# A change to a kernel

A Trainium2 kernel in Tile. Each change is traced through the code before it is run; then its result is given, and at the end why.

## The inputs

From the reference program:

~~~python
D_MODEL = 1024
BATCH = 1
SEQ = 512
DEPTH = 1
DEC_BATCH = 1
DEC_SEQ = 512
PAST_LEN = 128
MIX_WIDTH = D_MODEL
ATTN_HEAD_DIM = 64
ATTN_WIDTH = MIX_WIDTH // 2
ATTN_HEADS = ATTN_WIDTH // ATTN_HEAD_DIM
ATTN_KV_HEADS = 2
ATTN_GROUP = ATTN_HEADS // ATTN_KV_HEADS
KV_WIDTH = ATTN_KV_HEADS * ATTN_HEAD_DIM
WINDOW = 128
BLOCK = 128
RET_WIDTH = MIX_WIDTH - ATTN_WIDTH
RET_HEAD_DIM = 128
RET_HEADS = RET_WIDTH // RET_HEAD_DIM
RET_CHUNK = 128
D_FF = 4 * D_MODEL
N_MOD = 6
EPS = 1e-6
NEG_INF = -1e30
IN_SIZES = (ATTN_WIDTH, KV_WIDTH, KV_WIDTH, RET_WIDTH, RET_WIDTH, RET_WIDTH, RET_WIDTH)
IN_WIDTH = sum(IN_SIZES)
IN_OFFSETS = tuple(int(o) for o in np.cumsum(IN_SIZES)[:-1])
kernel_name = "hymba_swa_retention_adaln_encoder"
_drawn_inputs = setup_inputs
def setup_inputs(seed: int = 0) -> dict:
    key = jax.random.key(seed)
    ks = jax.random.split(key, 16)
    f32 = jnp.float32
    base_decay = jnp.log(jnp.exp2(5.0 + jnp.arange(RET_HEADS, dtype=f32)) - 1.0)
    return {
        "x_prompt": jax.random.normal(ks[0], (BATCH, SEQ, D_MODEL), f32),
        "x_sample": jax.random.normal(ks[1], (DEC_BATCH, DEC_SEQ, D_MODEL), f32),
        "c_prompt": jax.random.normal(ks[2], (BATCH, D_MODEL), f32),
        "c_sample": jax.random.normal(ks[3], (DEC_BATCH, D_MODEL), f32),
        "w_ada": jax.random.normal(ks[4], (DEPTH, D_MODEL, N_MOD * D_MODEL), f32) * 0.02,
        "b_ada": jax.random.normal(ks[5], (DEPTH, N_MOD * D_MODEL), f32) * 0.01,
        "norm1_g": 1.0 + 0.02 * jax.random.normal(ks[6], (DEPTH, D_MODEL), f32),
        "w_in": jax.random.normal(ks[7], (DEPTH, D_MODEL, IN_WIDTH), f32) * D_MODEL ** -0.5,
        "attn_sink": 0.5 * jax.random.normal(ks[8], (DEPTH, ATTN_HEADS), f32),
        "ret_decay_fwd": base_decay[None] + 0.1 * jax.random.normal(ks[9], (DEPTH, RET_HEADS), f32),
        "ret_decay_bwd": base_decay[None] + 0.1 * jax.random.normal(ks[10], (DEPTH, RET_HEADS), f32),
        "w_out": jax.random.normal(ks[11], (DEPTH, MIX_WIDTH, D_MODEL), f32) * MIX_WIDTH ** -0.5,
        "norm2_g": 1.0 + 0.02 * jax.random.normal(ks[12], (DEPTH, D_MODEL), f32),
        "w_mlp1": jax.random.normal(ks[13], (DEPTH, D_MODEL, D_FF), f32) * D_MODEL ** -0.5,
        "w_mlp2": jax.random.normal(ks[14], (DEPTH, D_FF, D_MODEL), f32) * D_FF ** -0.5,
        "final_g": 1.0 + 0.02 * jax.random.normal(ks[15], (D_MODEL,), f32),
    }
def setup_inputs(seed=0):
    import zlib
    import numpy as np
    out = dict(_drawn_inputs(seed))
    spreads = {}
    factors = {'b_ada': 3.116, 'norm1_g': 6.945, 'attn_sink': 8.0, 'norm2_g': 4.995, 'final_g': 2.829}
    for name, (base, spread) in spreads.items():
        noise = np.random.default_rng([zlib.crc32(name.encode()), seed]).standard_normal(out[name].shape)
        drawn = base * np.exp(spread * noise) if base else spread * noise
        out[name] = __import__('jax').numpy.asarray(drawn.astype(out[name].dtype))
    for name, factor in factors.items():
        out[name] = (out[name] * factor).astype(out[name].dtype)
    return out
~~~

## The kernel

This version passes the check below. Parts that the changes do not touch are left out, as marked.

~~~python
import math
from contextlib import ExitStack
import concourse.bass as bass
import concourse.tile as tile
from concourse import mybir
from concourse.masks import make_identity
from concourse._compat import with_exitstack
F32 = mybir.dt.float32
F32R = mybir.dt.float32r
BF16 = mybir.dt.bfloat16
AF = mybir.ActivationFunctionType
ALU = mybir.AluOpType
P = 128
NB = 2
S = 512
D = 1024
KC = D // P
NT = S // P
EPS = 1e-6
FF = 4096
AH, AHD = 8, 64
RH, RHD = 4, 128
MASKED = 1e34
N_R4 = 32
@with_exitstack
def trunk_kernel(ctx, tc, x0, x1, c0, c1, w_ada, b_ada, norm1_g, w_in, attn_sink, decay_f, decay_b,
# ... lines 27 to 32 left out
    const = ctx.enter_context(tc.tile_pool(name="const", bufs=1))
    front = ExitStack()
    work = front.enter_context(tc.tile_pool(name="work", bufs=1))
    banks_open = ExitStack()
    psum = banks_open.enter_context(tc.tile_pool(name="psum", bufs=1, space=bass.MemoryType.PSUM))
    mixer = ExitStack()
    mwork = mixer.enter_context(tc.tile_pool(name="mwork", bufs=1))
    x2s = tc.dram_tile((NB * S, D), F32, name="x2s")
    gates = tc.dram_tile((2 * NB, D), F32, name="gates")
    def mm_bank(name):
        return psum.tile([P, 512], F32, tag="mm", name=name, bufs=3)
    def aux_bank(name):
        return psum.tile([P, 512], F32, tag="aux", name=name, bufs=5)
    def r4(name, dtype=F32R):
        return work.tile([P, 2, 512], dtype, tag="r4", name=name, bufs=N_R4)
    def r4f(name):
        return r4(name, F32).rearrange("p a n -> p (a n)")
    def f2(name, dtype=F32):
        return work.tile([P, 512], dtype, tag="f2", name=name, bufs=8)
    def junk(name):
        return work.tile([P, 1024], BF16, tag="f2", name=name, bufs=8)
    def small(shape, name, tag="small", bufs=24):
        return work.tile(shape, F32, tag=tag, name=name, bufs=bufs)
    def f(ap):
        return ap.bitcast(F32)
    spare_ws = object()
    in_order = tc.keep_in_program_order
    def pin(start):
        before = {}
        for i in list(nc.cur_bb.bb.instructions)[start:]:
            if i.engine in before:
                tc.add_manual_dep(i, before[i.engine].name, mybir.DependencyInfo(
                    mybir.DependencyClass.NoSync, mybir.DependencyReason.DATA), reason="order")
            before[i.engine] = i
    def raw_unit(src, name, spare=False):
        t = r4f(f"raw_{name}") if spare else work.tile([P, 1024], F32, tag="raw", name=f"raw_{name}", bufs=3)
        n = src.shape[1] * src.shape[2]
        nc.sync.dma_start(t[:, :n].rearrange("p (a n) -> p a n", n=src.shape[2]), src)
        return t
    def split_high(t, name, pool=None):
        if pool is spare_ws:
            w = [r4(f"w{s}_{name}").rearrange("p a n -> p (a n)") for s in "hl"]
        else:
            w = [(pool or work).tile([P, 1024], F32R, tag="ws", name=f"w{s}_{name}", bufs=4) for s in "hl"]
        nc.scalar.copy(w[0], t)
        return w
    def split_unit(src, name, lo_engine, pool=None):
        t = raw_unit(src, name)
        w = split_high(t, name, pool)
        lo_engine.tensor_sub(w[1], t, f(w[0]))
        return [x.rearrange("p (a n) -> p a n", n=src.shape[2]) for x in w]
    kept = {}
    def keep_unit(key, w):
        d = kept[key] = tc.dram_tile((P, 2, 1024), F32, name=f"kept_{key}")
        for s in range(2):
            nc.sync.dma_start(d[:, s, :], f(w[s]).rearrange("p a n -> p (a n)"))
    def kept_unit(key, name, n, lows=None):
        w = []
        for s in range(2):
            pool, tag, bufs = ((work, "ws", 4), lows or (work, "raw", 3))[s]
            t = pool.tile([P, 1024], F32R, tag=tag, name=f"w{'hl'[s]}_{name}", bufs=bufs)
            nc.sync.dma_start(f(t), kept[key][:, s, :])
            w.append(t.rearrange("p (a n) -> p a n", n=n))
        return w
    def cols_unit(wt, k0, nk, col, n):
        return wt[k0 * P:(k0 + nk) * P, col:col + n].rearrange("(k p) n -> p k n", p=P)
    def mm3(ps, lhs, rhs, start, stop):
        nc.tensor.matmul(ps, lhs[0], rhs[0], start=start, stop=False)
        nc.tensor.matmul(ps, lhs[0], rhs[1], start=False, stop=False)
        nc.tensor.matmul(ps, lhs[1], rhs[0], start=False, stop=stop)
    ident = const.tile([P, P], F32, name="ident")
    make_identity(nc, ident)
    ones_r = const.tile([P, P], F32R, name="ones_r")
    ones_f = f2("ones_f")
    nc.vector.memset(ones_f[:, :P], 1.0)
    nc.vector.tensor_copy(ones_r, ones_f[:, :P])
    pairing = const.tile([4, 2], F32, name="pairing")
    nc.vector.tensor_tensor(pairing, ident[:4, 0:2], ident[:4, 2:4], ALU.add)
    neghalf = const.tile([P, 4], F32, name="neghalf")
    nc.vector.memset(neghalf, -0.5)
    def load_x_tile(b, t):
        xt = r4f(f"x_{b}_{t}")
        in_order(nc.sync.dma_start(xt, xin[b][t * P:(t + 1) * P, :]))
        return xt
    xt0 = [load_x_tile(0, t) for t in range(2)]
    rows = const.tile([80, P], F32, name="rows")
    for r0, src in ((0, c0[0]), (8, c1[0]), (16, norm1_g[0]), (24, norm2_g[0]), (32, b_ada)):
        n = src.shape[0] // P
        in_order(nc.sync.dma_start(rows[r0:r0 + n, :], src.rearrange("(r p) -> r p", p=P)))
    dec = const.tile([P, 2, RH], F32, name="dec")
    nc.gpsimd.dma_start(dec[:, 0, :], decay_f.broadcast_to([P, RH]))
    nc.gpsimd.dma_start(dec[:, 1, :], decay_b.broadcast_to([P, RH]))
    sink = const.tile([P, AH], F32, name="sink")
    nc.gpsimd.dma_start(sink, attn_sink.broadcast_to([P, AH]))
    cols = const.tile([P, 80], F32, name="cols")
    gcol = (cols[:, 16:24], cols[:, 24:32])
    bcol = cols[:, 32:80]
    cact = const.tile([P, KC, NB], F32, name="cact")
    c4 = const.tile([P, KC, 4], F32R, name="c4")
    onep = const.tile([P, KC], F32, name="onep")
    def conditioning():
# ... lines 134 to 136 left out
        th = small([P, 16], "cth")
        nc.scalar.activation(th, cols[:, 0:16], AF.Tanh, scale=0.5)
        yield
        nc.vector.scalar_tensor_tensor(cact.rearrange("p k b -> p b k"), th.rearrange("p (b k) -> p b k", b=NB), 1.0,
                                       cols[:, 0:16].rearrange("p (b k) -> p b k", b=NB), ALU.add, ALU.mult)
        nc.vector.tensor_scalar(cact, cact, 0.5, None, ALU.mult)
        yield
        nc.vector.tensor_scalar(onep, bcol[:, KC:2 * KC], 1.0, None, ALU.add)
        nc.vector.tensor_copy(c4[:, :, 0:2], cact)
        nc.vector.tensor_sub(c4[:, :, 2:4], cact, f(c4[:, :, 0:2]))
        yield
    mod_a = [const.tile([P, KC, NB], F32, name=f"mod_a{i}") for i in range(2)]
    mod_s = [const.tile([P, KC, NB], F32, name=f"mod_s{i}") for i in range(2)]
    def finish_mod(which, is_scale, k0, nk, m):
        base = (which * 3 + (1 if is_scale else 0)) * KC
        for b in range(NB):
            bc = bcol[:, base + k0:base + k0 + nk]
            if is_scale:
                dst = mod_a[which][:, k0:k0 + nk, b]
                nc.vector.scalar_tensor_tensor(dst, m[b], 1.0, bc, ALU.add, ALU.add)
                nc.vector.tensor_tensor(dst, dst, gcol[which][:, k0:k0 + nk], ALU.mult)
            else:
                nc.vector.tensor_tensor(mod_s[which][:, k0:k0 + nk, b], m[b], bc, ALU.add)
    def first_mod(is_scale, kc, m):
        if is_scale:
            nc.vector.tensor_scalar(mod_a[0][:, kc, :], m, onep[:, kc:kc + 1], gcol[0][:, kc:kc + 1], ALU.add, ALU.mult)
        else:
            nc.vector.tensor_scalar(mod_s[0][:, kc, :], m, bcol[:, kc:kc + 1], None, ALU.add)
    def ada_sums(name, ws, done, stops=(), paired=False):
        split = isinstance(ws[0], list)
        m = 4 if split else NB
        pm = aux_bank(f"pm_{name}")
        out = pm[:m, :256].rearrange("p (c n) -> p c n", c=2)
        for kk in range(KC):
            kh, k = divmod(kk, 4)
            sides = [(c4, w) for w in ws[kh]] if split else [(cact, ws[kh].rearrange("p (c k n) -> p c k n", c=2, n=P))]
            for s, (c_, w) in enumerate(sides):
                nc.tensor.matmul(out, c_[:, kk, :], w[:, :, k, :], start=(kk == 0 and s == 0),
                                 stop=(kk == KC - 1 and s == len(sides) - 1))
            if kk in stops:
                yield
        mr = small([4, 256], f"mr_{name}", tag="mr", bufs=2)
        nc.scalar.copy(mr[:m, :], pm[:m, :256])
        yield
        pt = aux_bank(f"pmt_{name}")
        for c in range(2):
            mc = mr[:m, c * P:(c + 1) * P]
            if paired:
                nc.tensor.matmul(pt[:, c * 2:c * 2 + 2], mc, pairing, start=True, stop=True)
            else:
                nc.tensor.transpose(pt[:, c * m:c * m + m], mc, ident[:m, :m])
        if split and not paired:
            m4 = small([P, 2, 4], f"m4_{name}")
            nc.vector.tensor_copy(m4.rearrange("p c s -> p (c s)"), pt[:, 0:8])
            ms = small([P, 2, 2], f"ms_{name}")
            nc.vector.tensor_tensor(ms, m4[:, :, 0:2], m4[:, :, 2:4], ALU.add)
        else:
            ms = pt[:, 0:4].rearrange("p (c b) -> p c b", c=2)
        for c in range(2):
            done(c, ms[:, c, :])
        yield
    def ada_partial(col, name, acc):
        for b in range(NB):
            acc.append(f2(f"adacc_{name}_{b}"))
        for kq in range(4):
            t = raw_unit(cols_unit(w_ada, kq * 2, 2, col, 512), f"ada2_{name}_{kq}")
            for k in range(2):
                kk = kq * 2 + k
                for b in range(NB):
                    src = t[:, k * 512:(k + 1) * 512]
                    cb = cact[:, kk, b:b + 1]
                    if kk == 0:
                        nc.scalar.activation(acc[b], src, AF.Copy, scale=cb)
                    elif b == 0:
                        nc.vector.scalar_tensor_tensor(acc[b], src, cb, acc[b], ALU.mult, ALU.add)
                    else:
                        pr = f2(f"adap_{name}_{kk}")
                        nc.scalar.activation(pr, src, AF.Copy, scale=cb)
                        nc.gpsimd.tensor_tensor(acc[b], acc[b], pr, ALU.add)
            yield
    def ada_columns(which, is_scale):
        base = which * 3 + (1 if is_scale else 0)
        for cg in range(2):
            acc = []
            yield from ada_partial(base * D + cg * 512, f"c{base}_{cg}", acc)
            yield
            m = []
            for b in range(NB):
                pt = aux_bank(f"pact_{base}_{cg}_{b}")
                for c in range(4):
                    nc.tensor.transpose(pt[:, c * P:(c + 1) * P], acc[b][:, c * P:(c + 1) * P], ident)
                mt = small([P, 4], f"mt_{base}_{cg}_{b}")
                nc.vector.tensor_reduce(mt, pt.rearrange("p (c q) -> p c q", q=P), mybir.AxisListType.X, ALU.add)
                m.append(mt)
            finish_mod(which, is_scale, cg * 4, 4, m)
    def ada_gate(which):
        base = which * 3 + 2
        for cg in range(2):
            cs = slice(cg * 512, (cg + 1) * 512)
            acc = []
            yield from ada_partial(base * D + cg * 512, f"g{base}_{cg}", acc)
            br = f2(f"br_{base}_{cg}")
            nc.sync.dma_start(br[0:1, :], b_ada[base * D + cg * 512:base * D + (cg + 1) * 512].rearrange("(o d) -> o d", o=1))
            sps = []
            for b in range(NB):
                nc.vector.tensor_tensor(acc[b][0:1, :], acc[b][0:1, :], br[0:1, :], ALU.add)
                sp = [f2(f"adsp_{base}_{cg}_{b}_{i}", F32R) for i in range(2)]
                nc.scalar.copy(sp[0], acc[b])
                nc.vector.tensor_sub(sp[1], acc[b], f(sp[0]))
                sps.append(sp)
            yield
            for b in range(NB):
                sp = sps[b]
                pg = aux_bank(f"pg_{base}_{cg}_{b}")
                nc.tensor.matmul(pg[0:2, :], ones_r[:, 0:2], sp[0], start=True, stop=False)
                nc.tensor.matmul(pg[0:2, :], ones_r[:, 0:2], sp[1], start=False, stop=True)
                nc.scalar.copy(acc[b][0:1, :], pg[0:1, :])
                nc.gpsimd.dma_start(gates[which * NB + b:which * NB + b + 1, cs], acc[b][0:1, :])
    def gate_row(which, b, cs):
        g_ = f2(f"gate_{which}_{b}_{cs.start}")
        n = cs.stop - cs.start
        tc.keep_in_program_order(
            nc.sync.dma_start(g_, gates[which * NB + b:which * NB + b + 1, cs].broadcast_to([P, n])))
        return g_
    def rms_rstd(ssq, name, engine=nc.vector):
        v = small([P, 1], f"rv_{name}")
        engine.tensor_scalar(v, ssq, 1.0 / D, EPS, ALU.mult, ALU.add)
        r = small([P, 1], f"rr_{name}")
        nc.gpsimd.tensor_tensor(r, v, neghalf[:, 0:1], ALU.pow)
        return r
    def transposed(tiles, kc, name):
        pt = aux_bank(name)
        for t in range(NT):
            nc.tensor.transpose(pt[:, t * P:(t + 1) * P], tiles[t][:, kc * P:(kc + 1) * P], ident)
        return pt
    def x_rstd(b, t, xt):
        ssq = small([P, 1], f"ssq_{b}_{t}")
        nc.scalar.activation(junk(f"jk_{b}_{t}"), xt, AF.Square, accum_out=ssq)
        return rms_rstd(ssq, f"x_{b}_{t}")
    def x_scale(xt, r):
        nc.vector.tensor_scalar(xt, xt, r, None, ALU.mult)
    def modulated(which, b, kc, src):
        dst = r4(f"h_{which}_{b}_{kc}")
        t = f2(f"hm_{which}_{b}_{kc}")
        nc.vector.tensor_scalar(t, src, mod_a[which][:, kc, b:b + 1], mod_s[which][:, kc, b:b + 1], ALU.mult, ALU.add)
        nc.scalar.copy(dst[:, 0, :], t)
        (nc.vector if kc % 2 == 0 or which == b == 0 else nc.gpsimd).tensor_sub(dst[:, 1, :], t, f(dst[:, 0, :]))
        return dst
    def split2(ps_, name):
        d = r4(name)
        nc.scalar.copy(d[:, 0, :], ps_)
        nc.vector.tensor_sub(d[:, 1, :], ps_, f(d[:, 0, :]))
        return d
    def take_k(b, bank):
        ks = []
        for g in range(2):
            k_ = r4(f"ks_{b}_{g}")
            own, oth = slice(g * 64, g * 64 + 64), slice(64 - g * 64, 128 - g * 64)
            src = bank[own, :]
            nc.scalar.copy(k_[own, 0, :], src)
            nc.scalar.copy(k_[oth, 0, :], src)
            nc.vector.tensor_sub(k_[own, 1, :], src, f(k_[own, 0, :]))
            nc.vector.tensor_sub(k_[oth, 1, :], src, f(k_[own, 0, :]))
            ks.append(k_)
        return ks
    def copied(bank, name):
        vt = f2(f"vt_{name}")
        nc.scalar.copy(vt, bank)
        return vt
    def natural(vt, name):
        pv = aux_bank(f"pvt_{name}")
        for t in range(NT):
            nc.tensor.transpose(pv[:, t * P:(t + 1) * P], vt[:, t * P:(t + 1) * P], ident)
        return pv
    def take_v(b, vt):
        pv = natural(vt, f"a{b}").rearrange("p (t g e) -> p t g e", t=NT, g=2)
        va = r4(f"va_{b}").rearrange("p a n -> p (a n)").rearrange("p (t g s e) -> p t g s e", t=NT, g=2, s=2)
        nc.scalar.copy(va[:, :, :, 0, :], pv)
        nc.vector.tensor_sub(va[:, :, :, 1, :], pv, f(va[:, :, :, 0, :]))
        return va
    def take_q(b, c, bank):
        q2 = r4(f"qs_{b}_{c}")
        for e in range(2):
            own, oth = slice(e * 64, e * 64 + 64), slice(64 - e * 64, 128 - e * 64)
            nc.scalar.copy(q2[own, e, :], bank[own, :])
            nc.vector.tensor_sub(q2[oth, e, :], bank[own, :], f(q2[own, e, :]))
        return [q2[:, 0, :], q2[:, 1, :]]
    def take_gate(name, bank):
        g_ = f2(f"rg_{name}")
        nc.scalar.activation(g_, bank, AF.Tanh, scale=0.5)
        nc.vector.scalar_tensor_tensor(g_, g_, 1.0, bank, ALU.add, ALU.mult)
        return g_
    def attn_block(b, g, i, qs, k_, a, mix):
# ... lines 330 to 335 left out
        st = [mwork.tile([P, 384], F32, tag="st", name=f"st_{nm}_{hh}", bufs=8) for hh in range(4)]
# ... lines 337 to 349 left out
        for hh in range(4):
            nc.scalar.activation(st[hh][:, :w], st[hh][:, :w], AF.Exp, bias=negm[:, hh:hh + 1], scale=0.125,
                                 accum_out=den[:, hh:hh + 1])
        nc.scalar.activation(es, es, AF.Exp)
# ... lines 354 to 356 left out
        for hh in range(4):
            if hh % 2 == 0:
                nc.scalar.activation(st[hh][:, :w], st[hh][:, :w], AF.Copy, scale=rden[:, hh:hh + 1])
            else:
                nc.vector.tensor_scalar(st[hh][:, :w], st[hh][:, :w], rden[:, hh:hh + 1], None, ALU.mult)
        yield 2
        pts = []
        for jj in range(nj):
            pt = aux_bank(f"ppt_{nm}_{jj}")
            for hh in range(4):
                nc.tensor.transpose(pt[:, hh * P:(hh + 1) * P], st[hh][:, jj * P:(jj + 1) * P], ident)
            pts.append(split2(pt, f"pt_{nm}_{jj}"))
        yield 1
        va = a["v"]
        po = aux_bank(f"po_{nm}")
        for jj in range(nj):
            for s in range(2):
                nc.tensor.matmul(po, va[:, j0 + jj, g].rearrange("p s e -> p (s e)"), pts[jj][:, s, :],
                                 start=(jj == 0 and s == 0), stop=(jj == nj - 1 and s == 1))
        tmp = f2(f"otmp_{nm}")
        nc.scalar.copy(tmp[0:64, :], po[64:128, :])
        of = mix[g][:, :, isl]
# ... lines 379 to 382 left out
    def ret_head(b, h, q_, k_, v_, sg, mix):
        nm = f"{b}_{h}"
        dtab = decay_table(b, h)
        py = aux_bank(f"py_{nm}")
        sc = [None] * NT
        def scores(sb):
            ssl = slice(sb * P, (sb + 1) * P)
            psc = aux_bank(f"prs_{nm}_{sb}")
            mm3(psc, (k_[:, 0, ssl], k_[:, 1, ssl]), (q_[:, 0, :], q_[:, 1, :]), True, True)
            sf = f2(f"rsf_{nm}_{sb}")
            o = 384 - sb * P
            nc.vector.scalar_tensor_tensor(sf, psc, RHD ** -0.5, dtab[:, o:o + 512], ALU.mult, ALU.mult)
            sc[sb] = r4(f"rsc_{nm}_{sb}")
            nc.scalar.copy(sc[sb][:, 0, :], sf)
            nc.vector.tensor_sub(sc[sb][:, 1, :], sf, f(sc[sb][:, 0, :]))
        def values(sb):
            hsl = slice(h * P, (h + 1) * P)
            mm3(py, (v_[sb][:, 0, hsl], v_[sb][:, 1, hsl]), (sc[sb][:, 0, :], sc[sb][:, 1, :]), sb == 0, sb == NT - 1)
# ... lines 401 to 404 left out
        for sb in range(NT):
# ... lines 406 to 408 left out
            if sb < NT - 1:
                yield 1
        yt = f2(f"ryt_{nm}")
        nc.scalar.copy(yt, py)
        yield 1
# ... lines 414 to 423 left out
        rs = small([P, NT], f"rrs_{nm}")
        nc.gpsimd.tensor_tensor(rs, va, neghalf[:, :NT], ALU.pow)
        yn = f2(f"ryn_{nm}")
        for t in range(NT):
            nc.vector.tensor_scalar(yn[:, t * P:(t + 1) * P], pn[:, t * P:(t + 1) * P], mv[:, t, 0:1],
# ... lines 429 to 434 left out
    sink8 = const.tile([P, AH], F32, name="sink8")
    TW = 896
    dl = mwork.tile([P, TW], F32, name="dl")
    nc.gpsimd.iota(dl, pattern=[[1, TW]], base=-384, channel_multiplier=-1, allow_small_or_imprecise_dtypes=True)
    bias_t = mwork.tile([P, AH, 384], BF16, name="bias_t")
    def masked_distance():
        nc.vector.tensor_scalar(sink8, sink, 8.0, None, ALU.mult)
        di = r4f("di")
        da, dm = di[:, :384], di[:, 384:768]
        nc.vector.scalar_tensor_tensor(da, dl[:, 256:640], -1.0, dl[:, 256:640], ALU.mult, ALU.max)
        nc.vector.tensor_scalar(dm, da, 128.5, MASKED, ALU.is_gt, ALU.mult)
        nc.vector.tensor_tensor(da, da, dm, ALU.add)
        return da
    def bias_tables(da):
        for h in range(AH):
            nc.scalar.activation(bias_t[:, h, :], da, AF.Copy, scale=-8.0 * 2.0 ** -(h + 1))
            yield
    lg = const.tile([P, 2, RH], F32, name="lg")
    nlb = const.tile([P, RH], F32, name="nlb")
    def log_decays():
# ... lines 455 to 457 left out
        z = small([P, 8], "lg_z")
        nc.scalar.activation(z, ax, AF.Exp, scale=-1.0)
        yield
        z2 = small([P, 8], "lg_z2")
# ... lines 462 to 482 left out
    def decay_table(b, h):
        if b == 1:
            dt = mwork.tile([P, TW], F32, tag="dtab", name=f"dtab_{b}_{h}", bufs=2)
# ... lines 486 to 488 left out
        dt = mwork.tile([P, TW], F32, tag="dtab", name=f"dtab_{b}_{h}", bufs=2)
# ... lines 490 to 494 left out
        return dt
    background, stages, active, extra, later = [], [], [], [], []
    clock = [0, 0.0]
    def tick_background():
        while background:
            if next(background[0], "end") != "end":
                return
            background.pop(0)
    def tick_stage(force=False):
        while stages and len(active) < 2:
            kind, start = stages.pop(0)
            active.append([start(), 0, kind])
        for a in active:
            if a[1] <= clock[0] or force:
# ... lines 509 to 515 left out
    def between(rate):
        clock[0] += 1
        for item in [x for x in later if x[0] <= clock[0]]:
            later.remove(item)
            item[1]()
        if extra:
            if next(extra[0], "end") == "end":
                extra.pop(0)
        clock[1] = min(clock[1] + rate, 3.0)
        while clock[1] >= 1.0 and tick_stage():
            clock[1] -= 1.0
    def flush():
        while later or extra or stages or active:
            clock[0] += 1
            for item in later:
                item[1]()
            later.clear()
            while extra:
                if next(extra[0], "end") == "end":
                    extra.pop(0)
            if stages or active:
                tick_stage(True)
    class Unit:
        def __init__(self, load, use, done=None, keep=None):
            self.load, self.use, self.done, self.keep = load, use, done, keep
    def run_units(units, rate, hooks={}, pace=1.0):
        due = 0.0
        nxt = units[0].load()
        for n, u in enumerate(units):
            cur, nxt = nxt, (units[n + 1].load() if n + 1 < len(units) else None)
            if u.keep is not None:
                u.keep(cur)
            for _ in u.use(cur):
                between(rate)
            due += pace
            if due > 0.999:
                due -= 1.0
                tick_background()
            if n in hooks:
                hooks[n]()
    def proj_unit(hT, col, name, done):
        key = f"in{col}"
        def load():
            if hT is hT_of[1]:
                return kept_unit(key, name, P)
            return split_unit(cols_unit(w_in, 0, KC, col, P), name, nc.gpsimd)
        def use(w):
            bank = mm_bank(f"pj_{name}")
            for k in range(KC):
                mm3(bank, (w[0][:, k, :], w[1][:, k, :]), (hT[k][:, 0, :], hT[k][:, 1, :]), k == 0, k == KC - 1)
                if k == 3:
                    yield
            done(bank)
            yield
        return Unit(load, use, done, None if hT is hT_of[1] else lambda w: keep_unit(key, w))
    mixes = [[], []]
    att = [{}, {}]
    def attn_ready(b, g):
        a = att[b]
        for i in range(NT):
            stages.append(("attention", lambda i=i: attn_block(b, g, i, a["q"][2 * g] + a["q"][2 * g + 1], a["k"][g], a, mixes[b])))
    def attn_units(hT, b):
        a = att[b]
        a["q"] = []
        def dk(bank):
            a["k"] = take_k(b, bank)
        def dv(bank):
            vt = copied(bank, f"a{b}")
            def go():
                a["v"] = take_v(b, vt)
            later.append((clock[0] + 1, go))
            mixes[b].extend(r4(f"mix_{b}_{i}", F32) for i in range(2))
        def dq(bank):
            a["q"].append(take_q(b, len(a["q"]), bank))
            if len(a["q"]) % 2 == 0:
                attn_ready(b, len(a["q"]) // 2 - 1)
        return ([proj_unit(hT, 512, f"k{b}", dk), proj_unit(hT, 640, f"v{b}", dv)]
                + [proj_unit(hT, c * P, f"q{b}_{c}", dq) for c in range(4)])
    ret_v = [[], []]
    hT_of = [[], []]
    def ret_v_units(hT, b):
        banks = []
        def unit(kq):
            key = f"rv{kq}"
            def load():
                if b == 1:
                    return kept_unit(key, f"rv{b}_{kq}", 512)
                return split_unit(cols_unit(w_in, kq * 2, 2, 1792, 512), f"rv{b}_{kq}", nc.gpsimd)
            def use(w):
                if kq == 0:
                    banks.extend((mm_bank if t < 3 else aux_bank)(f"pj_rv{b}_{t}") for t in range(NT))
                for t in range(NT):
                    tsl = slice(t * P, (t + 1) * P)
                    for k in range(2):
                        kk = kq * 2 + k
                        mm3(banks[t], (hT[kk][:, 0, tsl], hT[kk][:, 1, tsl]), (w[0][:, k, :], w[1][:, k, :]),
                            kk == 0, kk == KC - 1)
                    if kq == 3:
                        ret_v[b].append(split2(banks[t], f"rv_{b}_{t}"))
                    if t == 1:
                        yield
                yield
            return Unit(load, use, None, (lambda w: keep_unit(key, w)) if b == 0 else None)
        return [unit(kq) for kq in range(4)]
    def ret_units(hT, b, h):
        r = {}
        nm = f"{b}_{h}"
        def dq(bank):
            r["q"] = split2(bank, f"rq_{nm}")
        def dk(bank):
            r["k"] = split2(bank, f"rk_{nm}")
        def dg(bank):
            sg = take_gate(nm, bank)
            if h % 2 == 0:
                mixes[b].append(r4(f"mix_{b}_{2 + h // 2}", F32))
            stages.append(("retention", lambda: ret_head(b, h, r["q"], r["k"], ret_v[b], sg, mixes[b])))
        return [proj_unit(hT, 768 + h * P, f"rq{nm}", dq),
                proj_unit(hT, 1280 + h * P, f"rk{nm}", dk), proj_unit(hT, 2304 + h * P, f"rg{nm}", dg)]
    def out_units(b, late=None):
        mix = mixes[b]
        x2 = [None] * NT
        def x2_tile(t):
            if b == 0:
                return r4f(f"x2_{b}_{t}")
            return late.tile([P, 2, 512], F32, tag="lx", name=f"x2_{b}_{t}", bufs=4).rearrange("p a n -> p (a n)")
        ss = [small([P, 2], f"ss2_{b}_{t}", tag="ss2", bufs=8) for t in range(NT)]
        banks, gr, halves = {}, {}, {}
        def unit(hf, kq):
            hs = slice(hf * 512, (hf + 1) * 512)
            key = f"wo{hf}_{kq}"
            def load():
                if b == 1:
                    w = kept_unit(key, f"wo{b}_{hf}_{kq}", 512, (late, "ws2", 3))
                else:
                    w = split_unit(cols_unit(w_out, kq * 2, 2, hf * 512, 512), f"wo{b}_{hf}_{kq}", nc.gpsimd)
                if hf == 0:
                    ms = halves[kq] = []
                    for k in range(2):
                        m_ = r4(f"ms_{b}_{kq}_{k}")
                        nc.scalar.copy(m_[:, 0, :], mix[kq][:, k, :])
                        nc.vector.tensor_sub(m_[:, 1, :], mix[kq][:, k, :], f(m_[:, 0, :]))
                        ms.append(m_)
                if kq == 2:
                    gr[hf] = gate_row(0, b, hs)
                return w, halves[kq]
            def use(wm):
# ... lines 662 to 664 left out
                for t in range(NT):
                    tsl = slice(t * P, (t + 1) * P)
                    for k in range(2):
                        kk = kq * 2 + k
                        mm3(banks[hf][t], (ms[k][:, 0, tsl], ms[k][:, 1, tsl]), (w[0][:, k, :], w[1][:, k, :]),
                            kk == 0, kk == KC - 1)
                    if t == 1:
                        yield
                if kq == 3:
                    for t in range(NT):
                        if hf == 0:
                            x2[t] = x2_tile(t)
                            tc.keep_in_program_order(nc.sync.dma_start(x2[t], xin[b][t * P:(t + 1) * P, :]))
                        g_ = f2(f"go_{b}_{hf}_{t}")
                        nc.vector.tensor_tensor(g_, banks[hf][t], gr[hf], ALU.mult)
                        nc.vector.tensor_tensor(x2[t][:, hs], x2[t][:, hs], g_, ALU.add)
                    def squares():
                        for t in range(NT):
                            nc.scalar.activation(junk(f"jk2_{b}_{hf}_{t}")[:, :512], x2[t][:, hs], AF.Square,
                                                 accum_out=ss[t][:, hf:hf + 1])
                    if hf == 0:
                        later.append((clock[0] + 2, squares))
                    else:
                        halves["squares"] = squares
                yield
            return Unit(load, use, None, (lambda wm: keep_unit(key, wm[0])) if b == 0 else None)
        def norm2():
            halves["squares"]()
# ... lines 693 to 702 left out
            for kc in range(KC):
                if kc % 2 == 0:
                    hr.append(r4(f"hr_{b}_{kc // 2}", F32))
                pt = transposed(x2, kc, f"px2_{b}_{kc}")
                dst, a_, s_ = hr[kc // 2][:, kc % 2, :], mod_a[1][:, kc, b:b + 1], mod_s[1][:, kc, b:b + 1]
                if kc % 2 == 0:
                    nc.scalar.activation(dst, pt, AF.Identity, bias=s_, scale=a_)
                else:
                    nc.vector.tensor_scalar(dst, pt, a_, s_, ALU.mult, ALU.add)
# ... lines 712 to 715 left out
    NPAIR = FF // P // 2
    GP = 4
# ... lines 718 to 720 left out
    def half(b):
        return slice(0, 512) if b is None else slice(b * 256, (b + 1) * 256)
    def split_to(hi, lo, src):
        nc.scalar.copy(hi, src)
        nc.vector.tensor_sub(lo, src, f(hi))
    def h_combos(b):
        hr, t1 = hraw[b], [None, None]
        blocks = [[hr[2 * k + kp][:, :, j * 256:(j + 1) * 256] for k in range(2) for j in range(2)] for kp in range(2)]
        for p in range(7):
            for kp in range(2):
                b11, b12, b21, b22 = blocks[kp]
                if p == P6:
                    t1[kp] = f2(f"ht1_{b}_{kp}").rearrange("p (k n) -> p k n", k=2)
                    nc.vector.tensor_sub(t1[kp], b12, b11)
                    nc.vector.tensor_sub(b12, b22, b12)
# ... lines 736 to 743 left out
    class FirstPair:
        def __init__(self, n, late):
            self.n, self.late = n, late
            self.raw = []
            for k in range(2):
                t = work.tile([P, 1024], F32, tag="raw", name=f"raw_w1_{n}_{k}", bufs=3).rearrange("p (k n) -> p k n", n=256)
                nc.sync.dma_start(t, cols_unit(w_mlp1, 4 * k, 4, n * 256, 256))
                self.raw.append(t)
            self.left = {}
        def pair(self, name, own):
            pool, tag, bufs = (self.late, "ws2", 3) if own else (work, "ws", 4)
            return pool.tile([P, 1024], F32R, tag=tag, name=f"wc_{self.n}_{name}", bufs=bufs)
        def prep(self, p):
            r1, r2 = self.raw
            c = lambda t: t.rearrange("p (s k n) -> p s k n", s=2, n=P)
            w = lambda t: t.rearrange("p (k n) -> p k n", n=256)
            F1, F2 = slice(0, P), slice(P, 256)
            if p in (P1, P2):
                t = c(self.pair(f"a{p}", True))
                split_to(t[:, 0], t[:, 1], (r1 if p == P1 else r2)[:, :, F1])
                self.left[p] = t[:, 0], t[:, 1]
            elif p == P6:
                self.s1 = f2(f"ws1_{self.n}").rearrange("p (k n) -> p k n", n=P)
                nc.vector.tensor_tensor(self.s1, r1[:, :, F2], r2[:, :, F2], ALU.add)
                nc.vector.tensor_sub(r1[:, :, F2], r1[:, :, F1], r1[:, :, F2])
# ... lines 769 to 772 left out
                self.left[P7] = h[:, :, F2], l[:, :, F2]
            elif p == P5:
                t = c(self.pair("s1", True))
                split_to(t[:, 0], t[:, 1], self.s1)
                self.left[P5] = t[:, 0], t[:, 1]
            elif p == P4:
                nc.vector.tensor_sub(r2[:, :, F1], r2[:, :, F1], r1[:, :, F1])
                h, l = w(self.pair("s4h", False)), w(self.pair("s4l", False))
# ... lines 781 to 783 left out
        def room(self):
            n = self.n
            if n == 0:
                self.c = [f2(f"u_{n}_{i}") for i in range(4)]
            else:
                two = [self.four(f"u_{n}_{i}") for i in range(2)]
                self.c = [two[i // 2][:, i % 2, :] for i in range(4)]
        def four(self, name):
            if self.n % 2 == 0:
                return r4(name, F32)
            return self.late.tile([P, 2, 512], F32, tag="lx", name=name, bufs=4)
        def use(self, p, b=None):
# ... lines 796 to 810 left out
            src = bank[:, cs]
            relu2 = lambda t: nc.vector.scalar_tensor_tensor(t, t, 0.0, t, ALU.max, ALU.mult)
            if p == P1:
                nc.scalar.copy(c11, src)
            elif p == P2:
                nc.vector.tensor_tensor(c11, src, c11, ALU.add)
                relu2(c11)
            elif p == P6:
                nc.scalar.copy(c21, src)
            elif p == P7:
                nc.scalar.copy(c22, src)
            elif p == P5:
                nc.vector.tensor_tensor(c22, src, c22, ALU.add)
                relu2(c22)
            elif p == P4:
                nc.vector.tensor_tensor(c21, src, c21, ALU.add)
                relu2(c21)
# ... lines 828 to 830 left out
        def store(self):
            c11, c12, c21, c22 = self.c
            two = [self.four(f"s_{self.n}_{i}") for i in range(2)]
            s1, s2, s3, s4 = [two[i // 2][:, i % 2, :] for i in range(4)]
            nc.vector.tensor_tensor(s1, c12, c22, ALU.add)
            nc.vector.tensor_sub(s2, s1, c11)
            nc.vector.tensor_sub(s3, c11, c12)
            nc.vector.tensor_sub(s4, c21, s2)
            g, i = divmod(self.n, GP)
            for p, t in ((P1, c11), (P2, c21), (P4, c22), (P5, s1), (P6, s2), (P7, s3), (P3, s4)):
                nc.sync.dma_start(spill[g][p, :, i, :], t)
    xt0 += [load_x_tile(0, t) for t in range(2, NT)]
    wi, pairs = {}, {}
    def load_wi(kc):
        wi[kc] = raw_unit(cols_unit(w_in, kc, 1, 0, 768), f"wi_{kc}", spare=kc < 2)
    def load_one(kc):
        one = []
        for kh in range(2):
            t = r4f(f"raw_ada1_{kc}_{kh}")
            for s in range(2):
                in_order(nc.sync.dma_start(t[:, s * 512:(s + 1) * 512].rearrange("p (k n) -> p k n", n=P),
                                           cols_unit(w_ada, kh * 4, 4, s * D + kc * P, P)))
            one.append(t)
        return one
    def load_pair(kc):
        for s in (1, 0):
            for kh in range(2):
                pairs[kc, s, kh] = raw_unit(cols_unit(w_ada, kh * 4, 4, s * D + kc * P, 256), f"ada1_{kc}_{s}_{kh}", True)
    def high_pair(kc, s):
        for kh in range(2):
            t = pairs[kc, s, kh]
            pairs[kc, s, kh] = t, split_high(t, f"ada1_{kc}_{s}_{kh}", spare_ws if s == 0 else None)
    def low_pair(kc, s, kh, engine):
        t, w = pairs[kc, s, kh]
        engine.tensor_sub(w[1], t, f(w[0]))
        pairs[kc, s, kh] = [x.rearrange("p (k c n) -> p c k n", k=4, c=2) for x in w]
    def high_one(kc, kh):
        ones[kc][kh] = ones[kc][kh], split_high(ones[kc][kh], f"ada1_{kc}_{kh}", spare_ws)
    def low_one(kc, kh, engine):
        t, w = ones[kc][kh]
        engine.tensor_sub(w[1], t, f(w[0]))
        ones[kc][kh] = [x.rearrange("p (c k n) -> p c k n", c=2, n=P) for x in w]
    def one(kc, **kw):
        return ada_sums(f"{kc}", ones[kc], lambda c, m: first_mod(c == 1, kc, m), **kw)
    def pair(kc, s):
        return ada_sums(f"{kc}_{s}", [pairs[kc, s, kh] for kh in range(2)], lambda c, m: first_mod(s == 1, kc + c, m))
    def split_wi(kc, engine=nc.vector, low=nc.gpsimd):
        w = [r4(f"wi{s}_{kc}").rearrange("p a n -> p (a n)")[:, :768] for s in "hl"]
        if engine is nc.scalar:
            nc.scalar.copy(w[0], wi[kc][:, :768])
        else:
            nc.vector.tensor_copy(w[0], wi[kc][:, :768])
        low.tensor_sub(w[1], wi[kc][:, :768], f(w[0]))
        wi[kc] = w
    def take_xT(kc, pt):
        if kc % 2 == 0:
            pair = r4(f"xT_{kc}", F32)
            xT.extend([pair[:, 0, :], pair[:, 1, :]])
        if kc % 2 == 0:
            nc.scalar.copy(xT[kc], pt)
        else:
            nc.vector.tensor_copy(xT[kc], pt)
    def prepare(kc):
        hT[0].append(modulated(0, 0, kc, xT[kc]))
    def products(kc, c0, c1):
        w, h_ = wi[kc], hT[0][kc]
        for c in range(c0, c1):
            cs = slice(order[c] * P, (order[c] + 1) * P)
            mm3(open_banks[c], (w[0][:, cs], w[1][:, cs]), (h_[:, 0, :], h_[:, 1, :]), kc == 0, kc == KC - 1)
        if c1 == 6:
            for k in ([] if kc == 0 else [kc - 1] if kc < KC - 1 else [kc - 1, kc]):
                for s in range(2):
                    nc.scalar.dma_start(kept_first[:, :, s, k * P:(k + 1) * P],
                                        f(wi[k][s]).rearrange("p (c n) -> p c n", n=P))
# ... lines 905 to 909 left out
    for kc in range(2):
        ones.append(load_one(kc))
        load_wi(kc)
    load_pair(2)
# ... lines 914 to 917 left out
    def x_columns(t):
        for kc in range(6):
            nc.tensor.transpose(banks[kc][:, t * P:(t + 1) * P], xt0[t][:, kc * P:(kc + 1) * P], ident)
# ... lines 921 to 955 left out
    low_pair(2, 1, 0, nc.vector)
    low_pair(2, 1, 1, nc.gpsimd)
    first = attn_units(hT[0], 0)
    open_banks = [(mm_bank if c < 3 else aux_bank)(f"first_{c}") for c in range(6)]
# ... lines 960 to 968 left out
    low_pair(2, 0, 0, nc.vector)
    low_pair(2, 0, 1, nc.gpsimd)
    products(0, 2, 6)
    split_wi(2)
# ... lines 973 to 978 left out
    next(g)
    high_pair(4, 1)
    g = pair(2, 0)
    next(g)
    products(1, 1, 2)
    next(g)
    next(tables)
    prepare(2)
    low_pair(4, 1, 0, nc.vector)
    low_pair(4, 1, 1, nc.gpsimd)
    split_wi(3)
    prepare(3)
    products(1, 2, 6)
    logs = log_decays()
    for kc in range(4, KC, 2):
        high_pair(kc, 0)
        low_pair(kc, 0, 0, nc.vector)
        if kc > 4:
            next(logs)
        low_pair(kc, 0, 1, nc.gpsimd)
        products(kc - 2, 0, 3)
        g = pair(kc, 1)
        next(g)
        products(kc - 2, 3, 5)
        next(g)
        next(tables)
        split_wi(kc)
        if kc > 4:
            next(logs)
        products(kc - 2, 5, 6)
        g = pair(kc, 0)
        next(g)
        if kc + 2 < KC:
            load_pair(kc + 2)
            load_wi(kc + 2)
            load_wi(kc + 3)
            high_pair(kc + 2, 1)
        products(kc - 1, 0, 1)
        next(g)
        next(tables)
        prepare(kc)
        next(logs)
        if kc + 2 < KC:
            low_pair(kc + 2, 1, 0, nc.vector)
            low_pair(kc + 2, 1, 1, nc.gpsimd)
        split_wi(kc + 1, low=nc.gpsimd if kc == 4 else nc.vector)
        next(logs)
        prepare(kc + 1)
        next(logs)
        next(tables)
        products(kc - 1, 1, 6)
    next(tables)
    pin(start)
    products(KC - 2, 0, 6)
    for c in range(6):
        products(KC - 1, c, c + 1)
        first[c].done(open_banks[c])
    def norm_x1():
        xt = [load_x_tile(1, t) for t in range(NT)]
        for t in range(NT):
            x_scale(xt[t], x_rstd(1, t, xt[t]))
        yield
        yield
        for kc in range(KC):
            hT[1].append(modulated(0, 1, kc, transposed(xt, kc, f"px_1_{kc}")))
            yield
    background.extend([ada_gate(0), ada_columns(1, True), ada_columns(1, False)])
    units = ret_v_units(hT[0], 0)
    for h in range(RH):
        units += ret_units(hT[0], 0, h)
    run_units(units, 1.3, {9: lambda: extra.append(norm_x1())})
    units = attn_units(hT[1], 1) + ret_v_units(hT[1], 1)
    for h in range(RH):
        units += ret_units(hT[1], 1, h)
    run_units(units, 1.3, pace=0.7)
    units, norm2_0 = out_units(0)
    run_units(units, 1.0)
    flush()
    while background:
        tick_background()
    mixer.close()
    lates = ExitStack()
    late = lates.enter_context(tc.tile_pool(name="late", bufs=1))
    units, norm2_1 = out_units(1, late)
    pairs_1 = []
    def norm2_0_all():
        yield from norm2_0()
        for i, _ in enumerate(h_combos(0)):
            if i % 3 == 2:
                yield
        for p in (P1, P6):
            pairs_1[0].prep(p)
            yield
    def first_weights():
        pairs_1.append(FirstPair(0, late))
    extra.append(norm2_0_all())
    run_units(units, 0, {1: first_weights})
    while extra:
        if next(extra[0], "end") == "end":
            extra.pop(0)
    flush()
    pair = pairs_1[0]
    pair.room()
    for p in (P2, P5, P4):
        pair.prep(p)
    prep = norm2_1()
    for p in range(7):
        pair.use(p, 0)
        if p == P1:
            next(prep)
    with tc.issue_after(pair.last.ins):
        for _ in prep:
            pass
    combos = h_combos(1)
    nxt = FirstPair(1, late)
    background.append(ada_gate(1))
    for p in range(7):
        next(combos)
        next(combos)
        pair.use(p, 1)
        nxt.prep(p)
    pair.store()
    ng = NPAIR // GP
    raw_w, raw_u, left, right, t1 = {}, {}, {}, {}, {}
    acc, fin = {}, {}
    ends = {}
    def lx(name, dtype=F32):
        return late.tile([P, 2, 512], dtype, tag="lx", name=name, bufs=4)
    def load_w(g, k, j):
        for h in range(2):
            t = raw_w[g, k, j, h] = r4(f"w2_{g}_{k}{j}_{h}", F32)
            n0 = g * GP + 2 * h
            nc.sync.dma_start(t, w_mlp2.rearrange("(n k p) c -> p n k c", k=2, p=P)[:, n0:n0 + 2, k, j * 512:(j + 1) * 512])
    def load_u(g, p):
        for h in range(2):
            t = raw_u[g, p, h] = (r4 if g == 0 and p in (P1, P2) else lx)(f"ur_{g}_{p}_{h}", F32)
            in_order(nc.sync.dma_start(t, spill[g][p][:, 2 * h:2 * h + 2, :]))
    def split_pairs(name, src):
        hi, lo = r4(f"{name}h"), r4(f"{name}l")
        split_to(hi, lo, src)
        return hi, lo
    def prep(g, p):
        for h in range(2):
            b11, b12, b21, b22 = [raw_w.get((g, k, j, h)) for k in range(2) for j in range(2)]
            if p == P6:
# ... lines 1124 to 1133 left out
    def multiply(g, p, t):
# ... lines 1135 to 1137 left out
        if first and ti == 0:
            bank[own, th] = bps.tile([P, 2, 512], F32, tag=f"{own}{th}", name=f"{own}_{g}_{p}_{th}", bufs=1)
# ... lines 1140 to 1149 left out
    def gather(p, th, src):
        q = where[p]
        if (q, th) not in acc:
            tag, pool, bufs = homes[q]
            acc[q, th] = pool.tile([P, 2, 512], F32, tag=tag, name=f"acc_{q[0]}{q[1]}_{th}", bufs=bufs)
            nc.scalar.copy(acc[q, th], src)
        else:
            nc.vector.tensor_tensor(acc[q, th], src, acc[q, th], ALU.add)
    def cols_of(j):
        return slice(j * 512, (j + 1) * 512)
    def final_loads():
        for j in range(2):
            for b in range(NB):
                fin["g", b, j] = f2(f"fgate_{b}_{j}")
                in_order(nc.sync.dma_start(fin["g", b, j], gates[NB + b:NB + b + 1, cols_of(j)].broadcast_to([P, 512])))
            fin["f", j] = f2(f"fgain_{j}")
            in_order(nc.sync.dma_start(fin["f", j], final_g[cols_of(j)].rearrange("(o d) -> o d", o=1).broadcast_to([P, 512])))
    def final_rows(i):
        for t in range(4):
            r0 = (t // 2) * S + i * 256 + (t % 2) * P
            fin["x", i, t] = r4f(f"x2r_{i}_{t}")
            in_order(nc.sync.dma_start(fin["x", i, t], x2s[r0:r0 + P, :]))
    def gated_sums(q):
        for t in range(4):
            a = acc[q, t // 2][:, t % 2, :]
            x = fin["x", q[0], t][:, cols_of(q[1])]
            nc.vector.tensor_tensor(a, a, fin["g", t // 2, q[1]], ALU.mult)
            nc.vector.tensor_tensor(x, x, a, ALU.add)
    def gated_bank(q, t, src):
        a = acc[q, t // 2][:, t % 2, :]
        x = fin["x", q[0], t][:, cols_of(q[1])]
        nc.vector.tensor_tensor(a, src, fin["g", t // 2, q[1]], ALU.mult)
        nc.vector.tensor_tensor(x, x, a, ALU.add)
    def squares(q, t):
        i, j = q
        ss = small([P, 1], f"ssf_{i}_{t}_{j}")
        nc.scalar.activation(junk(f"jkf_{i}_{t}_{j}")[:, :512], fin["x", i, t][:, cols_of(j)], AF.Square, accum_out=ss)
        before = fin.get(("ms", i, t), EPS)
        ms = fin["ms", i, t] = small([P, 1], f"msf_{i}_{t}_{j}")
        nc.gpsimd.tensor_scalar(ms, ss, 1.0 / D, before, ALU.mult, ALU.add)
    def finish(i, t):
        r = small([P, 1], f"rf_{i}_{t}")
        nc.gpsimd.tensor_tensor(r, fin["ms", i, t], neghalf[:, 0:1], ALU.pow)
        x = fin["x", i, t]
        r0 = i * 256 + (t % 2) * P
        for j in range(2):
            nc.vector.scalar_tensor_tensor(x[:, cols_of(j)], x[:, cols_of(j)], r, fin["f", j], ALU.mult, ALU.mult)
            nc.sync.dma_start(yout[t // 2][r0:r0 + P, cols_of(j)], x[:, cols_of(j)])
    ahead = {P1: lambda: (load_w(0, 0, 0), load_u(0, P1)),
             P2: lambda: prep(0, P1),
             P6: lambda: (load_w(0, 1, 0), load_u(0, P2)),
             P5: lambda: prep(0, P2),
             P4: lambda: load_w(0, 0, 1),
             P3: lambda: load_w(0, 1, 1)}
    for n in range(1, NPAIR):
        pair, nxt = nxt, (FirstPair(n + 1, late) if n + 1 < NPAIR else None)
        pair.room()
        for p in range(7):
            pair.use(p)
            if nxt is not None:
                nxt.prep(p)
            elif p in ahead:
                ahead[p]()
        pair.store()
# ... lines 1214 to 1218 left out
    bps = ctx.enter_context(tc.tile_pool(name="bps", bufs=1, space=bass.MemoryType.PSUM, reuse_waits="tile"))
# ... lines 1220 to 1222 left out
    def loads(s):
        if 2 < s < len(steps):
            load_u(*steps[s])
    def weights(s):
        if 2 < s < len(steps):
            g, p = steps[s]
            for k, j in blocks.get(p, ()):
                load_w(g, k, j)
    for s, (g, p) in enumerate(steps[:-2]):
# ... lines 1232 to 1238 left out
        for t in range(4):
            src = multiply(g, p, t)
            if final and p == P4:
                gated_bank((1, 0), t, src[:, t % 2, :])
                squares((1, 0), t)
            elif t % 2 == 1:
                gather(p, t // 2, src)
        if final:
            if p == P2:
                final_rows(1)
                final_rows(0)
            elif p == P6:
                gated_sums((1, 0))
                gated_sums((0, 0))
            elif p == P7:
                gated_sums((1, 1))
                gated_sums((0, 1))
# ... lines 1256 to 1260 left out
        src = multiply(g, p, t)
# ... lines 1262 to 1267 left out
_INS = ['x_prompt', 'x_sample', 'c_prompt', 'c_sample', 'w_ada', 'b_ada', 'norm1_g', 'w_in', 'attn_sink',
        'ret_decay_fwd', 'ret_decay_bwd', 'w_out', 'norm2_g', 'w_mlp1', 'w_mlp2', 'final_g']
_OUTS = [((1, 512, 1024), 'float32'), ((1, 512, 1024), 'float32')]
def kernel(**inputs):
# ... lines 1272 to 1278 left out
    for name in _INS:
        a = _np.ascontiguousarray(inputs[name])
        arrays[f"in_{name}_dram"] = a
        args.append(nc.dram_tensor(f"in_{name}_dram", a.shape, _mybir.dt.from_np(a.dtype), kind="ExternalInput").ap())
    for i, (shape, dtype) in enumerate(_OUTS):
        dt = _mybir.dt.from_np(_np.dtype(dtype))
        args.append(nc.dram_tensor(f"out_{i}_dram", shape, dt, kind="ExternalOutput").ap())
# ... lines 1286 to 1290 left out
~~~

## The check

Each version is built for the chip and then run in the instruction-level simulator with its race detector on. The run must end, and the outputs must be finite and agree with the reference within bounds. A version can fail by a data race, a semaphore race, a deadlock, NaN or inf, wrong values, a read of memory that it has not written, or a refusal by the build. The simulator fills memory that was never written with NaN and refuses most reads of bytes that still belong to an earlier tile. Tile gives a tile its slot at its first write; tiles of one tag take their slots in the order in which the code first writes them, while other ready work may be reordered; a deadlock over slots is found when the kernel is built.

## Change 1, to the kernel above

~~~diff
--- before.py
+++ after.py
@@ -207,12 +207,8 @@
                     cb = cact[:, kk, b:b + 1]
                     if kk == 0:
                         nc.scalar.activation(acc[b], src, AF.Copy, scale=cb)
-                    elif b == 0:
+                    else:
                         nc.vector.scalar_tensor_tensor(acc[b], src, cb, acc[b], ALU.mult, ALU.add)
-                    else:
-                        pr = f2(f"adap_{name}_{kk}")
-                        nc.scalar.activation(pr, src, AF.Copy, scale=cb)
-                        nc.gpsimd.tensor_tensor(acc[b], acc[b], pr, ALU.add)
             yield
     def ada_columns(which, is_scale):
         base = which * 3 + (1 if is_scale else 0)
@@ -237,16 +233,12 @@
             yield from ada_partial(base * D + cg * 512, f"g{base}_{cg}", acc)
             br = f2(f"br_{base}_{cg}")
             nc.sync.dma_start(br[0:1, :], b_ada[base * D + cg * 512:base * D + (cg + 1) * 512].rearrange("(o d) -> o d", o=1))
-            sps = []
             for b in range(NB):
                 nc.vector.tensor_tensor(acc[b][0:1, :], acc[b][0:1, :], br[0:1, :], ALU.add)
                 sp = [f2(f"adsp_{base}_{cg}_{b}_{i}", F32R) for i in range(2)]
                 nc.scalar.copy(sp[0], acc[b])
                 nc.vector.tensor_sub(sp[1], acc[b], f(sp[0]))
-                sps.append(sp)
-            yield
-            for b in range(NB):
-                sp = sps[b]
+                yield
                 pg = aux_bank(f"pg_{base}_{cg}_{b}")
                 nc.tensor.matmul(pg[0:2, :], ones_r[:, 0:2], sp[0], start=True, stop=False)
                 nc.tensor.matmul(pg[0:2, :], ones_r[:, 0:2], sp[1], start=False, stop=True)
@@ -1046,11 +1038,11 @@
     units = ret_v_units(hT[0], 0)
     for h in range(RH):
         units += ret_units(hT[0], 0, h)
-    run_units(units, 1.3, {9: lambda: extra.append(norm_x1())})
+    run_units(units, 1.3, {9: lambda: extra.append(norm_x1())}, pace=0.5)
     units = attn_units(hT[1], 1) + ret_v_units(hT[1], 1)
     for h in range(RH):
         units += ret_units(hT[1], 1, h)
-    run_units(units, 1.3, pace=0.7)
+    run_units(units, 1.3)
     units, norm2_0 = out_units(0)
     run_units(units, 1.0)
     flush()
~~~

### Trace

1. The hunks in order.
   - `ada_partial`: for `kk > 0`, b=1 joins b=0 on the vector `scalar_tensor_tensor`. The `pr` tile (tag f2, 8 slots), its scalar write and the gpsimd add go.
   - `ada_gate`: `sps` goes, and the one `yield` after both batches becomes one per batch. Touched: f2 (`br`, `sp`, `acc`), the `pg_` banks (aux, 5) and the rows of `gates`.
   - First `run_units`: `pace=0.5` instead of 1.0.
   - Second `run_units`: pace 1.0 instead of 0.7.

2. Operands of the new vector instruction. `nc.vector.scalar_tensor_tensor(acc[b], src, cb, acc[b], ALU.mult, ALU.add)`: `src` is [P,512] F32 in SBUF, `cb` is a [P,1] F32 slice of `cact`, and `acc[b]` is [P,512] F32. All start at partition 0, so both SBUF tensor inputs share a quadrant, and the Trainium skill's quadrant hazard of the Vector engine does not arise. Output and second input are the same bytes with the same pattern, as b=0 has it. Legal.

3. Initialisation and arithmetic for b=1. At kk=0, `nc.scalar.activation(acc[b], src, AF.Copy, scale=cb)` writes the whole of `acc[1]`. kk=1, 4 and 7 each add src·cb once. The columns `k*512:(k+1)*512` of `t` match `kk = kq*2+k`. The eight products of the old code remain, and only the place of rounding can differ. Scalar to vector and vector to vector dependencies are on tracked tiles, so Tile inserts the waits, including the same-engine read after write. Values hold.

4. Does removing `pr` leave a wait behind? `pr` was a pool tile without manual semaphores; its releases go with it. f2 has fewer allocations in each partial sum. Closed.

5. `ada_gate` split. Is `sp` right for each batch? For b=0: the add of `br`, `sp` made, `yield`, then the matmuls with `sp[0]` and `sp[1]`, the copy to `acc[0][0:1]`, and the DMA. For b=1 the same with its own pair. `sp` is a local of the generator and survives the yield. `start=True` then `stop=True` on one bank per batch is unchanged. `br` is now read by b=1 after a yield, and its reference keeps it live. Good.

6. Now the ticks. `tick_background` advances one yield, and when a generator ends it goes on to the next in the same tick. Gate, before: (4+1)·2 = 10 yields; now (4+2)·2 = 12. Each `ada_columns`: (4+1)·2 = 10. Total before is 30 yields, ended by tick 31; now 32, ended by tick 33.

7. Ticks given. First run: 4 + 12 = 16 units; at pace 0.5, due reaches 1.0 at every second unit, so 8 ticks (16 before). Second run: 6 + 4 + 12 = 22 units at 1.0, so 22 ticks (before, 22·0.7 = 15.4, so 15). Before: 31, exactly the need. Now: 30, three short. Three ticks fall into `out_units(0)`, after units 0, 1 and 2 of 8.

8. Is `gates` read before it is written? `gate_row(0, b, hs)` runs in `load` at kq=2 of `out_units(0)`, so after tick 30. `ada_gate(0)` ends in tick 13, the fifth of the second run. Its four DMAs are traced before the read, and the DRAM tile is tracked. Closed.

9. Is `mod_a[1]` or `mod_s[1]` read before its write? The printed readers in `norm2` come through `norm2_0_all`, added to `extra` after `while background: tick_background()`, and through `norm2_1`, run later still. `norm_x1` and `modulated(0, ...)` read index 0, finished by the pinned front. Tick 33 writes the last of `mod_s[1]`. The three missing ticks do no harm here.

10. f2 over the new timing: can the 8 slots lock? A holder is dangerous only if its release needs a later f2 tile, since independent ready work may move ahead. `rg` tiles are of that kind: `ret_head` needs `rsf`, `ryt` and `ryn` first. Up to four can wait per batch. Gate cg=1 reaches its `sp` at ticks 11 and 12, after units 2 and 3 of the second run, where as many as four `rg_0_h` may be held. At tick 11 the gate holds acc0, acc1, `br`, sp0, sp1: with four `rg` that makes 9 by trace order.

11. Is that 9 a cycle? `br` is released by the b=1 add, which needs acc1 and `br` only, no slot. acc0 and the b=0 `sp` need only `pg` and a DMA. acc1 needs the later `sp` pair. The dangerous set at the first `sp` is four `rg` plus acc1, that is 5 of 8. The old form held both `sp` pairs and both acc (6) over its yield; the new form holds acc and one pair, with `br` freeable. A `pg` bank must follow the aux tiles traced during one unit, at most a few retention steps, against 5 banks with `py` held. How far the stages have got rests on `tick_stage` and `ret_head`, partly left out. The printed lines show no closed cycle, only little spare room.

12. The three late ticks in `out_units(0)`. At ticks 31 to 33 the last column group holds acc0 and acc1, and `gr[0]` enters at the load of unit 2. With up to four `rg_1_h` that is 7, leaving one slot for `rsf` or `ryt`. If more are wanted, acc0 and acc1 need no further f2 of their own to be freed: their work needs `raw` tiles and aux banks for `pact_`. The removal of `pr` is what makes this so. `raw` (3) is used briefly here: b=0 goes through `split_unit`, whose raw tile ends with the subtraction. In the second run, `kept_unit` lows hold up to two raw slots (current and next) and the background the third; the denser ticks add none at once, as one tick loads one `raw_unit`.

13. Aux at tick 33: perhaps one output bank (the lines that allocate it are left out), up to two `py`, a transient, and one `pact_` that its reduce frees. That fits in 5, as each `pact_` is reduced on tracing.

14. `small` (24): `mt` for two batches, read by `finish_mod` at once. No change.

15. `ada_gate(1)` later has 12 yields rather than 10. Its ticks lie in left-out lines, so whether it ends before `final_loads` cannot be read here; the printed lines give no sign of a fixed budget of ten.

16. PSUM collisions and semaphores: all accesses are through Tile tiles, with no manual semaphore. `mixer.close()` comes after the drain of background, so nothing is moved past a pool's end.

17. Weighing. The arithmetic is the same, and every DRAM and const reader follows its writer. The riskiest new access is the read of `gates` by `gate_row`, closed by the end of `ada_gate(0)` in tick 13 of 30. The remaining risk is a slot deadlock on f2 or aux through the moved ticks, possible but unsupported by a cycle, and the unseen ticking of `ada_gate(1)`. The forecast is a pass.

Verdict before the run: it passes the check (chance of passing: 77 in 100).

### Result

The version passed the check. It also gave the right result on a Trainium2 chip.

## Why change 1 passed

A near version deadlocked:

~~~text
DeadlockException: Deadlock detected!
Tile dtab_0_2_2292 (needed by I-2294, InstTensorScalarPtr from kernel.py::487) is waiting for a slot of tag 'dtab' of pool 'mwork' (bufs=2); all of that tag's slots are held by dtab_0_0_1739, dtab_0_1_1901.
Tile jk_1_0_1869 (needed by I-1870, InstActivation from kernel.py::270) is waiting for a slot of tag 'f2' of pool 'work' (bufs=8); all of that tag's slots are held by adacc_g2_0_0_1054, adacc_g2_0_1_1055, adsp_2_0_0_0_1829, adsp_2_0_0_1_1830, adsp_2_0_1_0_1834, adsp_2_0_1_1_1835, rg_0_0_1508, rg_0_1_1805.
[cut]
~~~

From that version to this one:

~~~diff
--- before.py
+++ after.py
@@ -234,5 +234,4 @@
             br = f2(f"br_{base}_{cg}")
             nc.sync.dma_start(br[0:1, :], b_ada[base * D + cg * 512:base * D + (cg + 1) * 512].rearrange("(o d) -> o d", o=1))
-            sps = []
             for b in range(NB):
                 nc.vector.tensor_tensor(acc[b][0:1, :], acc[b][0:1, :], br[0:1, :], ALU.add)
@@ -240,8 +239,5 @@
                 nc.scalar.copy(sp[0], acc[b])
                 nc.vector.tensor_sub(sp[1], acc[b], f(sp[0]))
-                sps.append(sp)
-            yield
-            for b in range(NB):
-                sp = sps[b]
+                yield
                 pg = aux_bank(f"pg_{base}_{cg}_{b}")
                 nc.tensor.matmul(pg[0:2, :], ones_r[:, 0:2], sp[0], start=True, stop=False)
~~~

The tightest place is the first group of `ada_gate(0)` under `pace=0.5`. Tick 5 comes after unit 9, and the hook of unit 9 then starts `norm_x1`, whose `jk_1_0` needs an f2 slot.

In the near version, tick 5 makes both pairs and stops at one `yield`. The message counts the eight slots: `adacc_g2_0_0`, `adacc_g2_0_1`, four `adsp_2_0_…`, `rg_0_0` and `rg_0_1`. The `pg_` matmuls that free the pairs are traced in tick 6, after unit 11.

The trips of units 10 and 11 resume `norm_x1` four times, so `px_1_0` and `px_1_1` take their aux turns ahead of `pg_`. Both need x tiles scaled after `jk`. That closes a likely cycle; the message is cut and names no aux wait.

With `yield` inside the batch loop, tick 5 makes only batch 0's pair: two acc, `br`, two `sp` and two `rg` make seven, which leaves a slot for `jk_1_0`. `br` needs only a vector add to be freed.

The first kernel also held both pairs when the hook of unit 9 ran (its tick 10, group 1), but at pace 1.0 the `pg_` tiles came after unit 10, before `px_1_0`.

The deciding rule is in the task's statement of Tile: tiles of one tag are first written in code order. The slot count comes from the message.

The trace in hindsight. The forecast was right. Step 11 decided it: the old form "held both `sp` pairs and both acc (6) over its yield", while the new one holds one pair. That is the protection. The trace applied it only to group 1 in the second run, and never followed the hook at unit 9, where `norm_x1` asks for `jk_1_0` while two `rg` tiles are held; so the real squeeze was left open.

Steps 10 to 13 rested partly on left-out lines (`ret_head`, `tick_stage`, `out_units`) and on guessed counts of `rg` tiles; step 15 rested on unseen ticks. The pass settles the doubts about f2, aux and `ada_gate(1)` for this schedule, and the chip run gave the right result.

To carry over. When background work in a kernel is re-paced, find the tick at which each generator pauses holding slots of a shared tag, and count them together with every tile that the stages and hooks request before its next tick, including tiles of a second tag that come ahead of the releasing instruction.
